# A change to a kernel

A Trainium2 kernel in raw Bass. Each change is traced through the code before it is run; then its result is given, and at the end why.

## The inputs

From the reference program:

~~~python
D_MODEL = 1024
BATCH = 1
SEQ = 256
DEPTH = 2
GRID_W = 64
CTX_LEN = 256
EPS = 1e-6
ROPE_BASE = 10000.0
F32 = jnp.float32
ML_HEADS = 4
ML_QK = 128
ML_V = 256
ML_CHUNK = 64
ML_QKW = ML_HEADS * ML_QK
ML_W = ML_HEADS * ML_V
SSD_HEADS = 16
SSD_P = 64
SSD_N = 64
SSD_GROUPS = 2
SSD_HPG = SSD_HEADS // SSD_GROUPS
SSD_CONV = 5
SSD_CHUNK = 64
SSD_W = SSD_HEADS * SSD_P
SSD_GN = SSD_GROUPS * SSD_N
SSD_XBC = SSD_W + 2 * SSD_GN
MLA_HEADS = 8
MLA_NOPE = 64
MLA_ROPE = 32
MLA_V = 64
MLA_Q_RANK = 384
MLA_KV_RANK = 256
MLA_SCALE = (MLA_NOPE + MLA_ROPE) ** -0.5
Q_BLOCK = 128
RW_HEADS = 16
RW_N = 64
RW_DECAY_RANK = 64
RW_A_RANK = 64
RW_GATE_RANK = 128
RW_W = RW_HEADS * RW_N
N_EXPERTS = 16
N_GROUPS = 4
EXPERTS_PER_GROUP = N_EXPERTS // N_GROUPS
TOP_K = 2
EXPERT_FF = 512
AB_SPLITS = (ML_QKW, ML_QKW, ML_W, ML_W, 2 * ML_HEADS, 2 * ML_HEADS, SSD_W, SSD_XBC, 2 * SSD_HEADS)
AB_IN = sum(AB_SPLITS)
AB_OUT = ML_W + SSD_W
MLA_IN = sum(MLA_SPLITS)
RW_IN = sum(RW_SPLITS)
~~~

The reference program's inputs, by name, type and shape:

~~~text
x: float32 [1, 256, 1024]
c: float32 [1, 1024]
ctx: float32 [1, 256, 1024]
c_ctx: float32 [1024]
w_mod: float32 [2, 1024, 6144]
b_mod: float32 [2, 6144]
norm_g: float32 [2, 4, 1024]
ab_w_in: float32 [1, 1024, 5424]
ab_w_out: float32 [1, 2048, 1024]
ml_i_bias: float32 [1, 2, 4]
ml_f_bias: float32 [1, 2, 4]
ml_norm: float32 [1, 1024]
ssd_conv_w: float32 [1, 5, 1280]
ssd_conv_b: float32 [1, 1280]
ssd_dt_bias: float32 [1, 2, 16]
ssd_a_log: float32 [1, 2, 16]
ssd_d: float32 [1, 16]
ssd_norm: float32 [1, 1024]
cd_w_in: float32 [1, 1024, 4128]
cd_w_out: float32 [1, 1536, 1024]
mla_qn: float32 [1, 384]
mla_w_uq: float32 [1, 384, 768]
mla_kvn: float32 [1, 256]
mla_w_ukv: float32 [1, 256, 1024]
rw_mu: float32 [1, 3456]
rw_w0: float32 [1, 2, 1024]
rw_w2: float32 [1, 2, 64, 1024]
rw_a0: float32 [1, 2, 1024]
rw_a2: float32 [1, 2, 64, 1024]
rw_g2: float32 [1, 128, 1024]
rw_kk: float32 [1, 1024]
rw_ka: float32 [1, 1024]
rw_rk: float32 [1, 16, 64]
rw_ln: float32 [1, 1024]
router_w: float32 [1024, 16]
router_bias: float32 [16]
exp_w_gate: float32 [2, 16, 1024, 512]
exp_w_up: float32 [2, 16, 1024, 512]
exp_w_down: float32 [2, 16, 512, 1024]
sh_w_gate: float32 [2, 1024, 512]
sh_w_up: float32 [2, 1024, 512]
sh_w_down: float32 [2, 512, 1024]
~~~

## The kernel

This version passes the check below. Parts that the changes do not touch are left out, as marked.

~~~python
from contextlib import ExitStack
import numpy as np
import concourse.bass as bass
from concourse import mybir
F32 = mybir.dt.float32
F32R = mybir.dt.float32r
ALU = mybir.AluOpType
ACT = mybir.ActivationFunctionType
AX = mybir.AxisListType
P = 128
D = 1024
KD = D // P
NC_, NL = 256, 256
T = NC_ + NL
# ... lines 15 to 19 left out
AH, NOPE, ROPE, AV = 8, 64, 32, 64
HD = NOPE + ROPE
# ... lines 22 to 24 left out
L = 64
# ... lines 26 to 43 left out
NVT = -(-NVEC // P)
# ... lines 45 to 48 left out
def constants():
# ... lines 50 to 59 left out
    for st, inc in (((s < t), (s <= t)), ((s > t), (s >= t))):
# ... lines 61 to 68 left out
    one = np.ones((P, 2, 8, L), np.float32)
# ... lines 70 to 72 left out
    rows = NL // 64
# ... lines 74 to 82 left out
        self.known, self.new, self.block = known, {}, 0
# ... lines 84 to 89 left out
    def tick(self, *labels):
        self.n += 1
        for label in map(self.steps.name, labels):
            self.steps.new[label] = [self.name, self.n]
        return 1
# ... lines 95 to 98 left out
    def wait_ge(self, sem, value):
        if sem is not None and self.waited.get(id(sem), 0) < value:
            self.waited[id(sem)] = value
            self.e.wait_ge(sem, value)
def program(nc, A, out, known):
    steps = Steps(known)
    with ExitStack() as ctx:
        def sb(name, shape):
            return ctx.enter_context(nc.sbuf_tensor(name, shape, F32))
        def semaphore(name):
            return ctx.enter_context(nc.semaphore(name))
        pe_done, act_done = semaphore("tensor_steps_done"), semaphore("scalar_steps_done")
        dve_done, pool_done = semaphore("vector_steps_done"), semaphore("gpsimd_steps_done")
        done = {"pe": pe_done, "act": act_done, "dve": dve_done, "pool": pool_done}
        pe, act, dve, pool = (Engine(n, s, steps) for n, s in done.items())
        sp = Engine("sp", None, steps)
        def at(label):
            name, value = steps.known.get(steps.name(label), (None, 0))
            return done.get(name), value
# ... lines 118 to 138 left out
        scratch = sb("scratch", [P, T])
# ... lines 140 to 144 left out
        with nc.sbuf_tensor("arena", [P, 35000], F32) as arena:
            pass
        ctx.enter_context(nc.sbuf_tensor("arena_for_experts", [P, PARTS], F32))
        parts = ctx.enter_context(nc.sbuf_tensor("parts", [P, 35000 - PARTS], F32R))
        banks = ctx.enter_context(nc.psum_tensor("banks", [P, 8, 512], F32))
        ps = [banks[:, i, :] for i in range(8)]
# ... lines 151 to 194 left out
        for n_, c_ in (("r", C_R), ("rk", C_RK), ("rv", C_RV)):
# ... lines 196 to 209 left out
        def stream_weights(last):
            while issued[0] <= min(last + NSLOT, len(pieces) - 1):
# ... lines 212 to 214 left out
                src, kt, n = pieces[i]
# ... lines 216 to 262 left out
        def mms(o, pairs, first=True, last=True):
# ... lines 264 to 276 left out
        def load_all():
            xin = region(0, TT, D)
            rows = region(4096, NVT, P)
            def sp_():
# ... lines 281 to 285 left out
                flat = {"norm_g": "l a (r p) -> (l a r) p", "b_mod": "l (r p) -> (l r) p", "c": "l (r p) -> (l r) p",
                        "c_ctx": "(r p) -> r p", "ssd_conv_w": "l a (r p) -> (l a r) p", "rw_w0": "l a (r p) -> (l a r) p",
                        "rw_a0": "l a (r p) -> (l a r) p", "rw_rk": "l (r q) n -> (l r) (q n)"}
                for n_, k_ in VEC_PARTS:
                    pat = flat.get(n_, "l (r p) -> (l r) p")
                    kw = {"q": 2} if n_ == "rw_rk" else {"p": P}
                    src = A[n_].rearrange(pat, **kw)
                    a0 = VEC[n_]
# ... lines 294 to 374 left out
        def modulation():
            rows = region(30000, 4, 512)
# ... lines 377 to 412 left out
        def rms_block(tag, src, n, cols, dim, use, sq_at, pool_=None, beside=None, sp_=None):
# ... lines 414 to 551 left out
        def scans(src, dst_f, dst_b, op, first):
            n = src[0].shape[0]
            unit = (ones if op == ALU.add else zeros)[0:n, 0:1]
            how = (ALU.mult, ALU.add) if op == ALU.add else (ALU.add, ALU.max)
# ... lines 556 to 801 left out
        def mlstm_out():
            sq = a_e.rearrange("p a b c -> p (a b) c")
            inv = a_q
            beside = Beside([0, 1, 2, 3, 4, 5], 4, [(0, 24, mod[:, 0:24])])
# ... lines 806 to 828 left out
        def ssd_prepare():
# ... lines 830 to 846 left out
            def read(e, copy, j):
                e.wait_ge(*at(("xt", j)))
                if j < 8:
                    tt, half = divmod(j, 2)
# ... lines 851 to 863 left out
        def ssd():
# ... lines 865 to 869 left out
            def pe_():
# ... lines 871 to 881 left out
                for it in range(n):
                    hd, d, p, hf = head(it)
                    if it + 2 < n:
                        expo(it + 2)
                    if hf == 0 and d == 0 and p >= 2:
                        pe.wait_ge(*at(("y read", p - 2)))
                    o = ps[4 + p % 2][64 * hf:64 * hf + 64]
                    for k, (s, spans) in enumerate(SPAN[d]):
                        pe.wait_ge(*at(("W", it, s)))
# ... lines 891 to 904 left out
            def dve_():
# ... lines 906 to 912 left out
                for it in range(n):
                    hd, d, p, hf = head(it)
                    if it + 1 < n:
                        mask(it + 1)
                    for s, spans in SPAN[d]:
                        dve.wait_ge(*at(("E", it, s)))
                        for c0, c1 in spans:
                            e = weights_of[it % 3][:, s, c0:c1]
                            nc.vector.scalar_tensor_tensor(
                                e, e, c_dt[:, s, d * SSH + hd:d * SSH + hd + 1], a_cb[:, hd // 8, s, c0:c1],
                                ALU.mult, ALU.mult).then_inc(dve_done, dve.tick(("W", it, s)))
# ... lines 924 to 938 left out
        def out_projection(l, mix, kt, c0, y, high_at, low_at, w_at):
# ... lines 940 to 961 left out
            def act_():
                def split_high(t):
# ... lines 964 to 966 left out
                    nc.scalar.activation(w_high[:, t % 2], landed(t), ACT.Copy).then_inc(act_done, act.tick(("w high", t)))
                split_high(0)
                split_high(1)
                for k in range(kt):
                    nc.scalar.activation(mix_high[:, k, :], mix[:, k, :], ACT.Copy).then_inc(act_done, act.tick(("mix high", k)))
# ... lines 972 to 977 left out
            def dve_():
# ... lines 979 to 981 left out
                for j in range(8):
                    dve.wait_ge(*at(("op", j)))
                    nc.vector.tensor_copy(y[:, j, c0:T], ps[j][:, 0:T - c0]).then_inc(dve_done, dve.tick(("op", "read", j)))
            block(pe_, act_, dve_, pool_, last=("out", l, 3))
        def out_projection_whole(l, mix, kt, c0, y):
# ... lines 987 to 993 left out
            def act_():
                for j in range(0, 8, 2):
                    act.wait_ge(*at(("op", j)))
                    nc.scalar.activation(y[:, j, c0:T], ps[j][:, 0:n], ACT.Copy).then_inc(act_done, act.tick(("op", "read", j)))
            def dve_():
                for j in range(1, 8, 2):
                    dve.wait_ge(*at(("op", j)))
                    nc.vector.tensor_copy(y[:, j, c0:T], ps[j][:, 0:n]).then_inc(dve_done, dve.tick(("op", "read", j)))
# ... lines 1002 to 1011 left out
        m_table = region(10168, 96).bitcast(mybir.dt.uint32)
        m_xt = region(8560, 2, KD, 2 * BLOCK)
        m_th = region(9584, 2, 2, 2 * BLOCK)
        m_vtok = region(4096, TT, D)
# ... lines 1016 to 1022 stand in the diff
        def moe_block(l, c0):
            n, nt, nb = T - c0, (T - c0) // P, n_blocks(l)
            in_place = [len(range(p, nb, 3)) for p in range(3)]
            first_of = [sum(in_place[:p]) for p in range(3)]
            ng = (nb + 1) // 2
            y0, x0, w0 = moe_blocks_before[0], x_pairs_before[0], list(loads_before)
# ... lines 1029 to 1034 left out
            def expert_weights(place, k):
                x = ring[:, (piece_at[("sh", l, 0)] + k) % NSLOT, :] if place == 2 else rooms[place][:, SLOT * k:SLOT * k + SLOT]
                return x.rearrange("p (k n) -> p k n", k=(8, 8, 4)[k])
# ... lines 1038 to 1048 left out
            sums, roots = m_t[:, 1600:1600 + nt], m_t[:, 1604:1604 + nt]
            aff, sel, rank, mask, weight, gates, slot1, late = range(8)
            lower, number, block_no = m_rc[:, 0:16].rearrange("p (i j) -> p i j", i=4), m_rc[:, 16:32], m_rc[:, 32:80]
            limits = m_rc[:, 80:80 + n // BLOCK - 1]
            slots = slot_ids.rearrange("p (t a) -> p t a", t=TT)
# ... lines 1054 to 1093 stand in the diff
            def pe_():
                for t in range(nt):
                    c = slice(c0 + t * P, c0 + t * P + P)
                    mms(ps[0][:, t * NE:(t + 1) * NE], [(m_v[:, k, c], m_rw[:, k, :]) for k in range(KD)]).then_inc(pe_done, pe.tick("logits"))
                for j in range(2 * nt):
                    t, half = divmod(j, 2)
# ... lines 1100 to 1124 left out
                for d in range(2 * nt):
                    t, half = divmod(d, 2)
# ... lines 1127 to 1134 left out
                    mms(ps[2 + d % 5], [(m_silu[:, k, t * P:(t + 1) * P], w[:, k, 512 * half:512 * half + 512]) for k in range(4)]).then_inc(
# ... lines 1136 to 1147 left out
                for t in range(nt):
                    pe.wait_ge(*at(("y scaled", t)))
                    for k in range(KD):
                        at_ = 256 * (k % 2) + P * (t % 2)
# ... lines 1152 to 1159 left out
            def turn_x(g):
                pe.wait_ge(x_landed[(x0 + g) % 2], 32 * ((x0 + g) // 2 + 1))
                pe.wait_ge(*at("positions used"))
                pe.wait_ge(*at(("x out", g - 1)))
                for k in range(KD):
                    m = nc.tensor.transpose(ps[7][:, k * 64:(k + 1) * 64], m_x[0:64, g % 2, k * P:(k + 1) * P], ident[0:64, 0:64])
# ... lines 1166 to 1173 stand in the diff
                for k in range(4 * part, 4 * part + 4):
                    x = m_xt[:, g % 2, k, BLOCK * (i % 2):BLOCK * (i % 2) + BLOCK]
                    for half in range(2):
# ... lines 1177 to 1184 stand in the diff
                pe.wait_ge(*at(("hidden out", i - 1)))
                for c in range(2):
                    m = nc.tensor.transpose(ps[2][:, c * 64:(c + 1) * 64], m_hid[0:64, c * P:(c + 1) * P], ident[0:64, 0:64])
                m.then_inc(pe_done, pe.tick(("hidden turned", i)))
            def down(i):
# ... lines 1190 to 1192 left out
                pe.wait_ge(down_landed[p], 16 * (w0[p] + i // 3 + 1))
                w = expert_weights(p, 2)
                for k in range(4):
                    half, c = divmod(k, 2)
# ... lines 1197 to 1200 left out
                m.then_inc(pe_done, pe.tick(("down", i)))
            def act_():
                act.wait_ge(*at("logits"))
                nc.scalar.activation(t16[aff], ps[0][:, 0:NE * nt].rearrange("p (t g e) -> p t g e", t=nt, g=4), ACT.Sigmoid).then_inc(act_done, act.tick("affinities"))
                for j in range(0, 2 * nt, 2):
                    act.wait_ge(*at(("tokens", j)))
                    nc.scalar.activation(m_vtok[:, j // 2, 0:512], ps[1 + j % 5], ACT.Copy).then_inc(act_done, act.tick(("tokens out", j)))
# ... lines 1208 to 1210 left out
                def load_x(g):
                    for j in range(2):
                        nc.scalar.dma_start(m_x[BLOCK * j:BLOCK * j + BLOCK, g % 2, :], x_sorted[rows_of(min(2 * g + j, nb - 1)), :]).then_inc(
# ... lines 1214 to 1218 left out
                def x_out(g):
                    act.wait_ge(*at(("x turned", g)))
                    act.wait_ge(*at(("gate up", 2 * g - 3)))
                    nc.scalar.activation(m_xt[:, g % 2].rearrange("p k t -> p (k t)"), ps[7], ACT.Copy).then_inc(act_done, act.tick(("x out", g)))
# ... lines 1223 to 1229 left out
                for i in range(nb + 2):
                    if i >= 2:
                        store_y(i - 2)
                    if i < nb:
                        act.wait_ge(*at(("gate up", i)))
# ... lines 1235 to 1241 left out
                for t in range(nt):
# ... lines 1243 to 1245 left out
                    nc.scalar.activation(roots[:, t:t + 1], sums[:, t:t + 1], ACT.Sqrt, bias=epsc[:], scale=1.0 / D).then_inc(act_done, act.tick(("y root", t)))
# ... lines 1247 to 1273 left out
            def route_slots():
# ... lines 1275 to 1294 left out
                used, expert, new = block_row[:, 0, :], block_row[:, 0, :], block_row[:, 1, :]
# ... lines 1296 to 1308 left out
            def dve_():
                one = nc.vector.scalar_tensor_tensor
# ... lines 1311 to 1324 left out
                for i in range(nb + 1):
                    if i > 0:
                        dve.wait_ge(*at(("hidden turned", i - 1)))
                        dve.wait_ge(*at(("down", i - 3)))
# ... lines 1329 to 1407 left out
        def project_mla():
# ... lines 1409 to 1419 left out
            def pool_():
# ... lines 1421 to 1424 left out
                for k in range(3):
                    dst = n_uqs[:, k, :].rearrange("p (h r) -> p h r", h=AH)
                    src = n_uq[:, k, :].rearrange("p (h x) -> p h x", h=AH)[:, :, NOPE:HD]
# ... lines 1428 to 1456 left out
        def attention_heads():
# ... lines 1458 to 1468 left out
            def dve_():
                for hd in range(AH):
                    dve.wait_ge(*at(("ah", 2 * hd)))
                    o, t = ps[(2 * hd) % 8], tmp[r, hd % 2, 0:NL]
                    one = nc.vector.scalar_tensor_tensor
# ... lines 1474 to 1489 left out
        def attention():
            n = 2 * AH
            neg, total, inv = n_stat[:, 0], n_stat[:, 1], n_stat[:, 2]
            def pe_():
# ... lines 1494 to 1498 left out
                for j in range(n):
# ... lines 1500 to 1509 left out
                    if hd % 2 == 0 and jt == 0:
                        pe.wait_ge(*at(("att read", hd // 2 - 2)))
                    rows = slice(64 * (hd % 2), 64 * (hd % 2) + 64)
                    mms(ps[4 + (hd // 2) % 2][rows, jt * P:(jt + 1) * P], [(n_vt[:, s, hd * AV:(hd + 1) * AV], n_pt[:, j % 2, s * P:(s + 1) * P]) for s in range(TT)]).then_inc(pe_done, pe.tick(("O", j)))
            def dve_():
                for j in range(n):
# ... lines 1516 to 1520 left out
                    if j % 4 == 3:
                        dve.wait_ge(*at(("O", j)))
                        nc.vector.tensor_copy(b_att[:, j // 4, :], ps[4 + (j // 4) % 2][:, 0:NL]).then_inc(dve_done, dve.tick(("att read", j // 4)))
            def act_():
                def turn(j):
                    act.wait_ge(*at(("turned", j)))
                    act.wait_ge(*at(("O", j - 2)))
                    nc.scalar.activation(n_pt[:, j % 2, :], ps[2 + j % 2], ACT.Copy).then_inc(act_done, act.tick(("PT", j)))
# ... lines 1529 to 1535 left out
        def project_rwkv():
# ... lines 1537 to 1565 left out
            def act_():
                def split_high(j):
# ... lines 1568 to 1570 left out
                    nc.scalar.activation(w_high[:, j % 2], landed(j), ACT.Copy).then_inc(act_done, act.tick(("w high", j)))
                split_high(0)
                split_high(1)
                for k in range(KD):
                    nc.scalar.activation(u_high[:, k, :], b_u[:, k, :], ACT.Copy).then_inc(act_done, act.tick(("u high", k)))
                for j, (_, _, dst, _) in enumerate(jobs):
# ... lines 1577 to 1581 left out
                    nc.scalar.activation(raw[:, j % 2, s, 1:257], ps[j % 8].rearrange("p (s t) -> p s t", s=2)[:, s],
                                                  ACT.Copy).then_inc(act_done, act.tick(("rw", "read", j)))
# ... lines 1584 to 1586 left out
            def dve_():
# ... lines 1588 to 1591 left out
                for j, (_, _, dst, m) in enumerate(jobs):
                    dve.wait_ge(*at(("rw", "read", j)))
# ... lines 1594 to 1596 left out
                    one = nc.vector.scalar_tensor_tensor
# ... lines 1598 to 1617 left out
        def key_norms():
# ... lines 1619 to 1647 left out
            def pool_():
                make_pick(pick)
                nc.gpsimd.memset(b_y, 0.0).then_inc(pool_done, pool.tick())
                for d in range(2):
                    nc.gpsimd.memset(st[d]["S"], 0.0).then_inc(pool_done, pool.tick())
            block(pe_, act_, dve_, pool_)
        ringflat = ring[:].rearrange("p s n -> p (s n)")
        def staging(d):
            def at(i):
                a = 512 * i
                flat = arena[:, 24064 + a:24064 + a + 8 * L] if d == 0 else ringflat[:, a:a + 8 * L]
                return flat.rearrange("p (h t) -> p h t", t=L)
# ... lines 1660 to 1667 stand in the diff
        natural = ("a", "b", "k", "r", "S", "Y1", "Y", "z", "za")
        banks_taken, bank_user = [0], [{}, {}]
        def rwkv_round(n, main, front):
            seg, i = main or (None, None)
            next_seg, j = front or (None, None)
            now = [dict(s, a=s[f"a{n % 2}"], r=s[f"r{n % 2}"], end=s[f"end{n % 2}"], sw=s[f"a{1 - n % 2}"], G=s[f"r{1 - n % 2}"],
                        Pexc=s[f"a{1 - n % 2}"], Pinc=s[f"r{1 - n % 2}"], next_a=s[f"a{1 - n % 2}"], next_r=s[f"r{1 - n % 2}"],
                        next_end=s[f"end{1 - n % 2}"]) for s in st]
            bank_no = {}
            def at_(label):
                return at((n,) + label)
# ... lines 1679 to 1685 stand in the diff
                c = first_column(seg, j, d) - base
                return x[:, :, c:c + L]
            def half(d, hf, n_):
                x = hf if d == 0 or n_ in natural else 1 - hf
# ... lines 1690 to 1702 stand in the diff
                        m = nc.tensor.matmul(view(d, n_)[half(d, hf, n_), p, :], now[d][a][rows, p, :], now[d][b][rows, p, :],
                                             start=q == 0, stop=q == len(pairs) - 1)
                    return m
                four = (0, 0), (1, 1), (0, 1), (1, 0)
                def both(n_, pairs):
                    for p in range(8):
# ... lines 1709 to 1714 stand in the diff
                            m = head(n_, pairs, d, p, hf)
                    m.then_inc(pe_done, pe.tick((n, n_ + " product", d)))
                def turned(n_, x):
                    for p in range(8):
                        for d, hf in four:
                            rows = slice(64 * hf, 64 * hf + 64)
                            m = nc.tensor.matmul(view(d, n_)[half(d, hf, n_), p, :], x[d][rows, p, :], ident[rows, rows], start=True, stop=True)
                    m.then_inc(pe_done, pe.tick((n, n_ + " product", 0), (n, n_ + " product", 1)))
                def low_rank(n_, w, x):
                    for p in range(8):
                        for d, hf in ((0, 0), (1, 1), (0, 1), (1, 0)):
                            rows, c = slice(64 * d, 64 * d + 64), first_column(next_seg, j, d)
                            m = nc.tensor.matmul(view(d, n_)[64 * hf:64 * hf + 64, p, :], w[rows, p * P + 64 * hf:p * P + 64 * hf + 64],
                                                 x[rows, c:c + L], start=True, stop=True)
                    m.then_inc(pe_done, pe.tick((n, n_ + " product", 0), (n, n_ + " product", 1)))
                def ready(n_, d, *labels):
                    bank_free(n_, d)
                    for label in labels:
                        pe.wait_ge(*at_((label, d)))
                if main:
                    take_bank("X")
                    for d in range(2):
                        bank_free("X", d)
                        pe.wait_ge(*at_last(("a", d)))
                        pe.wait_ge(*at_last(("b", d)))
                    both("X", [("b", "a")])
                    take_bank("bt")
# ... lines 1742 to 1751 stand in the diff
                        pe.wait_ge(*at_last(("k", d)))
                    turned("kt", [s["k"] for s in st])
                    take_bank("AK")
                    for d in range(2):
                        bank_free("AK", d)
# ... lines 1757 to 1770 left out
                if seg == 1:
                    take_bank("RB")
                    for d in range(2):
                        bank_free("RB", d)
# ... lines 1775 to 1788 stand in the diff
                        each("D4t", [("D2", "D2t")], d)
                    take_bank("vt")
                    for d in range(2):
                        bank_free("vt", d)
                    turned("vt", [chunk(b_v, seg, i, d) for d in range(2)])
                    take_bank("T4")
                    for d in range(2):
                        ready("T4", d, "T2", "D4t")
                        each("T4", [("D4t", "T")], d)
                    take_bank("D8t")
# ... lines 1799 to 1809 stand in the diff
                        bank_free("za", d)
                    low_rank("za", b_a2, b_al)
                if seg == 1:
                    take_bank("RK")
# ... lines 1814 to 1816 left out
                if main:
# ... lines 1818 to 1825 left out
                    take_bank("N")
                    for d in range(2):
                        ready("N", d, "T8", "Ot")
                        each("N", [("Ot", "T")], d)
                    take_bank("V1")
# ... lines 1831 to 1853 stand in the diff
                        ready("S", d, "U", "bt", "kt")
                    both("S", [("bt", "U"), ("kt", "vt")])
                if seg == 1:
                    take_bank("Y")
                    for d in range(2):
                        ready("Y", d, "RB", "RK")
                    both("Y", [("U", "RB"), ("vt", "RK")])
            def act_round():
                def fn(d, label, o, x, f=ACT.Copy, **kw):
                    nc.scalar.activation(o, x, f, **kw).then_inc(act_done, act.tick((n, label, d)))
                def copied(n_, d):
# ... lines 1865 to 1870 stand in the diff
                    for p in range(8):
                        m = nc.scalar.activation(x[:, p, :], view(d, n_)[:, p, :], ACT.Tanh, scale=0.5,
                                                 bias=half_bias[:, i, 8 * d + p:8 * d + p + 1])
                    m.then_inc(act_done, act.tick((n, n_ + " read", d), (n, "tanh " + n_, d)))
                    act.wait_ge(*at_(("tanh " + n_, d)))
                    fn(d, label, x, x, scale=0.5, bias=0.5)
                def decays(d):
                    s = now[d]
                    act.wait_ge(*at_(("G-sw", d)))
                    fn(d, "Pinv", s["Pinv"], s["G"], ACT.Exp, scale=LWC)
                    fn(d, "Pinc", s["Pinc"], s["G"], ACT.Exp, scale=-LWC)
                    fn(d, "Pexc", s["Pexc"], s["Pexc"], ACT.Exp, scale=-LWC)
                if main:
# ... lines 1884 to 1889 stand in the diff
                    for d in range(2):
                        copied("D2t", d)
                if front:
                    for d in range(2):
                        squashed("z", d, "sw", "sw", 0)
                if main:
                    for d in range(2):
                        copied("D4", d)
                    for d in range(2):
                        copied("D4t", d)
                    for d in range(2):
                        copied("vt", d)
                if front:
                    decays(0)
                if main:
                    for d in range(2):
                        copied("D8t", d)
                if front:
                    decays(1)
# ... lines 1909 to 1917 stand in the diff
                    dve.step(ins, *[(n, n_, d) for n_ in names])
                def mask(d, k):
                    return b_rmask[:, d, k, :].unsqueeze(1).to_broadcast([P, 8, L])
                def masked(n_, source, d, k, *names):
                    dve.wait_ge(*at_((source + " product", d)))
                    go(vmul(now[d][n_], view(d, source), mask(d, k)), d, n_, *names)
                def scan_decay(d):
                    s = now[d]
                    dve.wait_ge(*at_(("sw", d)))
                    flat = [x.rearrange("p h t -> p (h t)") for x in (s["G"], b_restart[:, d].rearrange(
                        "p (h t) -> p h t", t=L), s["sw"])]
                    if d:
                        flat = [x[:, ::-1] for x in flat]
                    go(v.tensor_tensor_scan(flat[0], flat[1], flat[2], 0.0, ALU.mult, ALU.add), d, "G")
                    go(vsub(s["Pexc"], s["G"], s["sw"]), d, "G-sw")
                def add_power(n_, d):
                    s = now[d]
                    dve.wait_ge(*at_((n_ + " product", d)))
                    go(vadd(s["T"], s["T"], view(d, n_)), d, n_, n_ + " read")
                def substituted(n_, d):
                    s = now[d]
# ... lines 1939 to 1944 stand in the diff
                    for d in range(2):
                        masked("Dt", "Xt", d, 4)
                    for d in range(2):
                        masked("Ot", "Xt", d, 5, "Xt read")
                    for d in range(2):
                        masked("AK", "AK", d, 0, "AK read")
                    for d in range(2):
                        go(vadd(now[d]["T"], now[d]["D"], stackid[:].unsqueeze(1).to_broadcast([P, 8, L])), d, "T1")
                    if seg == 1:
                        for d in range(2):
# ... lines 1955 to 1960 left out
                if main:
# ... lines 1962 to 1966 left out
                    for d in range(2):
                        s = now[d]
                        dve.wait_ge(*at_(("W1", d)))
                        dve.wait_ge(*at_(("W product", d)))
# ... lines 1971 to 1976 stand in the diff
                        dve.wait_ge(*at_(("Pexc", d)))
                        go(v.scalar_tensor_tensor(s["next_a"], s["Pexc"], -1.0, chunk(b_kk, next_seg, j, d), ALU.mult, ALU.mult), d, "a")
                        go(v.tensor_copy(s["next_end"], s["Pinc"][:, :, (L - 1) * (1 - d)]), d, "end")
                    for d in range(2):
                        s = now[d]
                        dve.wait_ge(*at_(("A kk", d)))
# ... lines 1983 to 1987 left out
                if seg == 1:
                    for d in range(2):
                        dve.wait_ge(*at_(("Y1 product", d)))
                        y = chunk(b_y, 1, i, d, NC_)
                        go(vadd(y, y, view(d, "Y1")), d, "Y1 read")
                if front:
# ... lines 1994 to 1997 left out
                    for d in range(2):
                        s = now[d]
                        dve.wait_ge(*at_(("t k", d)))
                        go(vmul(s["k"], s["t"], s["Pinv"]), d, "k")
                if main:
                    for d in range(2):
                        s = now[d]
                        end = s["end"].unsqueeze(2).to_broadcast([P, 8, L])
                        dve.wait_ge(*at_(("S product", d)))
                        go(vadd(s["S"], s["S"], view(d, "S")), d, "S read")
                        go(vmul(s["S"], s["S"], end), d, "S")
                    if seg == 1:
                        for d in range(2):
                            dve.wait_ge(*at_(("Y product", d)))
                            y = chunk(b_y, 1, i, d, NC_)
                            go(vadd(y, y, view(d, "Y")), d, "Y read")
            def pool_round():
                def go(ins, d, label):
                    pool.step(ins, (n, label, d))
# ... lines 2017 to 2020 left out
                if main:
                    pool.wait_ge(*at_(("RK product" if seg == 1 else "AK product", 1)))
                for d in range(2):
                    pool.wait_ge(*at_(("A", d)))
# ... lines 2025 to 2049 left out
        def rwkv_out():
            asum, bonus, sq = (region(24064 + 2048 * i, KD, NL) for i in range(3))
            root, pick = region(30208, NL, rows=16), region(30464, 30)
            def pe_():
# ... lines 2054 to 2064 left out
                for f in range(KD):
# ... lines 2066 to 2072 left out
                    mms(ps[3 + f % 3][:, 0:NL], [(b_g2[:, f * P:(f + 1) * P], b_gl)]).then_inc(pe_done, pe.tick(("gate", f)))
# ... lines 2074 to 2084 left out
            def dve_():
                one = nc.vector.scalar_tensor_tensor
# ... lines 2087 to 2096 left out
                for f in range(KD):
# ... lines 2098 to 2101 left out
                    dve.wait_ge(*at(("gate", f)))
# ... lines 2103 to 2107 left out
        def write_out():
# ... lines 2109 to 2117 left out
            def dve_():
                for j in range(4):
                    dve.wait_ge(*at(("turned", j)))
                    nc.vector.tensor_copy(o[:, j // 2, 512 * (j % 2):512 * (j % 2) + 512], ps[j]).then_inc(dve_done, dve.tick(("copied", j)))
            def sp_():
                for tt in range(2):
                    sp.wait_ge(*at(("copied", 2 * tt + 1)))
                    nc.sync.dma_start(out[0, tt * P:(tt + 1) * P, :], o[:, tt, :]).then_inc(output_written, 16)
                sp.wait_ge(output_written, 32)
# ... lines 2127 to 2176 left out
~~~

## The check

Each version is built for the chip and then run in the instruction-level simulator with its race detector on. The run must end, and the outputs must be finite and agree with the reference within bounds. A version can fail by a data race, a semaphore race, a deadlock, NaN or inf, wrong values, a read of memory that it has not written, or a refusal by the build. The simulator fills memory that was never written with NaN and refuses most reads of bytes that still belong to an earlier tile. The race detector takes semaphore waits and drains, with what follows from them, as order. Queue order serves between TensorE's matmuls and transposes, except in the row-tile case below; on another engine it does not order a compute instruction's write after an earlier compute instruction's read, whatever the distance. It also counts as data races, when nothing orders them, two engines on one PSUM bank and 32-partition quadrant, reads included; two matmuls from different row tiles of one tiling mode into one bank and quadrant; and two Pool instructions in which different Q7 cores both read or both write the same 16 partitions, the cores being counted from each operand's start partition. A wait on an engine's compute instruction covers its earlier compute instructions. Most reads of SBUF or PSUM bytes last written under another tensor's name are refused, padding included.

## Change 1, to the kernel above

~~~diff
--- before.py
+++ after.py
@@ -1016,7 +1016,7 @@
         m_silu = region(18616, 4, T)
         m_yg = region(10424, TT, 2, D)
         rooms = region(22712, 3 * SLOT), region(10424, 3 * SLOT)
-        gate_up_landed = [semaphore(f"gate_up_landed_{i}") for i in range(3)]
+        half_landed = [[semaphore(f"gate_up_half_{h}_landed_{i}") for i in range(3)] for h in range(2)]
         down_landed = [semaphore(f"down_landed_{i}") for i in range(3)]
         loads_before = [0, 0, 0]
         moe_blocks_before, x_pairs_before = [0], [0]
@@ -1054,40 +1054,44 @@
             slot_gates = slot_gate[:].rearrange("p (t a) -> p t a", t=TT)
             slot_rows = tiny[:, 8, :, 0:2]
             def sp_():
-                def load_part(i, k, expert, new=None):
-                    p = i % 3
-                    how = {} if new is None else {"cond": new}
-                    src = A[("exp_w_gate", "exp_w_up", "exp_w_down")[k]][l, bass.ds(expert, 1) if i else slice(0, 1)]
-                    nc.sync.dma_start(expert_weights(p, k), src.rearrange("o (k p) n -> p (o k) n", p=P), **how).then_inc(
-                        down_landed[p] if k == 2 else gate_up_landed[p], 16)
                 def number_at(b):
                     return nc.sync.value_load(m_table[0:1, b:b + 1], min_val=0, max_val=NE - 1)
-                for k in range(3):
-                    load_part(0, k, None)
+                def of_expert(name, i, expert):
+                    return A[name][l, bass.ds(expert, 1) if i else slice(0, 1)].rearrange("o (k p) n -> p (o k) n", p=P)
+                def load_half(i, h, expert, **how):
+                    p, k = i % 3, slice(4 * h, 4 * h + 4)
+                    nc.sync.dma_start(expert_weights(p, 0)[:, k, :], of_expert("exp_w_gate", i, expert)[:, k, :], **how).then_inc(half_landed[h][p], 16)
+                    nc.sync.dma_start(expert_weights(p, 1)[:, k, :], of_expert("exp_w_up", i, expert)[:, k, :], **how).then_inc(half_landed[h][p], 16)
+                def load_down(i, expert, **how):
+                    nc.sync.dma_start(expert_weights(i % 3, 2), of_expert("exp_w_down", i, expert), **how).then_inc(down_landed[i % 3], 16)
+                load_half(0, 0, None)
+                load_half(0, 1, None)
+                load_down(0, None)
                 sp.wait_ge(*at("block table"))
                 second, third = number_at(block_of(1)), number_at(block_of(2))
-                load_part(1, 0, second)
-                load_part(1, 1, second)
+                load_half(1, 0, second)
+                load_half(1, 1, second)
                 for k in range(2):
                     sp.wait_ge(*at(("let go", piece_at[("sh", l, k)])))
-                    load_part(2, k, third)
+                load_half(2, 0, third)
+                load_half(2, 1, third)
                 sp.wait_ge(*at(("let go", piece_at[("sh", l, 2)])))
-                load_part(1, 2, second)
-                load_part(2, 2, third)
-                def load_down(i, expert, new):
-                    sp.wait_ge(*at(("down", i - 3)))
-                    load_part(i, 2, expert, new)
+                load_down(1, second)
+                load_down(2, third)
                 for i in range(3, nb):
                     b = block_of(i)
                     expert = number_at(b)
                     new = nc.sync.value_load(m_table[0:1, 48 + b:49 + b], min_val=0, max_val=1)
+                    sp.wait_ge(*at(("first half", i - 3)))
+                    load_half(i, 0, expert, cond=new)
                     sp.wait_ge(*at(("gate up", i - 3)))
-                    load_part(i, 0, expert, new)
-                    load_part(i, 1, expert, new)
+                    load_half(i, 1, expert, cond=new)
                     if i > 3:
-                        load_down(i - 1, *before)
-                    before = expert, new
-                load_down(nb - 1, *before)
+                        sp.wait_ge(*at(("down", i - 4)))
+                        load_down(i - 1, before, cond=before_new)
+                    before, before_new = expert, new
+                sp.wait_ge(*at(("down", nb - 4)))
+                load_down(nb - 1, before, cond=before_new)
                 if issued[0] < len(pieces):
                     sp.wait_ge(*at(("down", max(range(2, nb, 3)))))
                     stream_weights(issued[0] - 1)
@@ -1166,8 +1170,8 @@
                 m.then_inc(pe_done, pe.tick(("x turned", g)))
             def gate_up(i, part):
                 p, g, o = i % 3, i // 2, ps[i % 2]
+                pe.wait_ge(half_landed[part][p], 32 * (w0[p] + i // 3 + 1))
                 if part == 0:
-                    pe.wait_ge(gate_up_landed[p], 32 * (w0[p] + i // 3 + 1))
                     pe.wait_ge(*at(("x out", g)))
                     pe.wait_ge(*at(("hidden", i - 2)))
                 up, gate = expert_weights(p, 1), expert_weights(p, 0)
@@ -1177,8 +1181,7 @@
                         c, r = slice(256 * half, 256 * half + 256), BLOCK * half
                         nc.tensor.matmul(o[r:r + BLOCK, 0:256], x, up[:, k, c], start=k == 0, stop=k == KD - 1)
                         m = nc.tensor.matmul(o[64 + r:64 + r + BLOCK, 0:256], x, gate[:, k, c], start=k == 0, stop=k == KD - 1)
-                if part == 1:
-                    m.then_inc(pe_done, pe.tick(("gate up", i)))
+                m.then_inc(pe_done, pe.tick(("gate up" if part else "first half", i)))
             def turn_hidden(i):
                 pe.wait_ge(*at(("hidden", i)))
                 pe.wait_ge(*at(("shared out", 2 * nt - 1)))
@@ -1660,8 +1663,18 @@
             s = {n_: at(i) for i, n_ in enumerate(
                 ("a0", "a1", "r0", "r1", "vt", "Ot", "RB", "RK", "D", "Dt", "D2", "D2t", "T", "S", "A", "t", "Pinv", "AK", "bt", "kt"))}
             s.update(b=s["A"], k=s["t"])
-            s.update(D4=s["D"], D4t=s["Dt"], D8t=s["D2t"], W=s["Dt"], N=s["D"], V1=s["D2"], V2=s["D2t"], V3=s["Dt"], U=s["D2t"])
-            flat = arena[:, 34304:34320] if d == 0 else ringflat[:, 11776:11792]
+            s.update(D4=s["D"], D4t=s["Dt"], D8t=s["D2t"], V1=s["D2"], V2=s["D2t"], V3=s["Dt"], U=s["D2t"])
+            s["W"] = (scratch[:] if d == 0 else arena[:, 0:512]).rearrange("p (h t) -> p h t", t=L)
+            s["N"] = ringflat[:, 10240 + 1024 * d:11264 + 1024 * d].rearrange("p (h t) -> p h t", t=2 * L)
+            place = {n_: i for i, n_ in enumerate(("a0", "a1", "r0", "r1", "vt", "Ot", "RB", "RK", "D", "Dt", "D2", "D2t", "T", "S", "A"))}
+            def beside(x, y):
+                a, b = 512 * place[x], 512 * place[y]
+                flat = arena[:, 24064 + a:] if d == 0 else ringflat[:, a:]
+                return flat[:, 0:2 * (b - a)].rearrange("p (s h t) -> p h s t", s=2, t=L) if b - a == 512 else \
+                    flat[:, 0:2 * (b - a)].rearrange("p (s x) -> p s x", s=2)[:, :, 0:512].rearrange("p s (h t) -> p h s t", t=L)
+            s["T D2"] = beside("D2", "T")
+            s["S b"] = beside("S", "A")
+            flat = arena[:, 34304 + 16 * d:34320 + 16 * d]
             s["end0"], s["end1"] = flat[:, 0:8], flat[:, 8:16]
             return s
         st = [staging(0), staging(1)]
@@ -1679,7 +1692,11 @@
             def at_last(label):
                 return at((n - 1,) + label)
             def view(d, n_):
-                return ps[4 * d + bank_no[n_]].rearrange("p (h t) -> p h t", t=L)
+                i, side = bank_no[n_]
+                if side is None:
+                    return ps[4 * d + i].rearrange("p (h t) -> p h t", t=L)
+                pair = banks[:, 4 * d + i:4 * d + i + 2, :].rearrange("p b (h s t) -> p (b h) s t", s=2, t=L)
+                return pair if side == 2 else pair[:, :, side, :]
             def first_column(seg, j, d):
                 return seg * 256 + (j * L if d == 0 else 192 - j * L)
             def chunk(x, seg, j, d, base=0):
@@ -1690,13 +1707,20 @@
                 return slice(64 * x, 64 * x + 64)
             def pe_round():
                 def take_bank(n_):
-                    bank_no[n_] = banks_taken[0] % 4
+                    bank_no[n_] = banks_taken[0] % 4, None
                     banks_taken[0] += 1
-                def bank_free(n_, d):
-                    if bank_no[n_] in bank_user[d]:
-                        m, user = bank_user[d][bank_no[n_]]
-                        pe.wait_ge(*at((m, user + " read", d)))
-                    bank_user[d][bank_no[n_]] = (n, n_)
+                def take_pair(n_, left, right):
+                    if banks_taken[0] % 4 == 3:
+                        banks_taken[0] += 1
+                    i = banks_taken[0] % 4
+                    banks_taken[0] += 2
+                    bank_no[n_], bank_no[left], bank_no[right] = (i, 2), (i, 0), (i, 1)
+                def bank_free(n_, d, *users):
+                    i, side = bank_no[n_]
+                    for b in (i, i + 1) if side == 2 else (i,):
+                        for m, user in bank_user[d].get(b, ()):
+                            pe.wait_ge(*at((m, user + " read", d)))
+                        bank_user[d][b] = tuple((n, u) for u in users or (n_,))
                 def head(n_, pairs, d, p, hf):
                     for q, (a, b) in enumerate(pairs):
                         rows = half(d, hf, a)
@@ -1709,6 +1733,24 @@
                         for d, hf in four:
                             m = head(n_, pairs, d, p, hf)
                     m.then_inc(pe_done, pe.tick((n, n_ + " product", 0), (n, n_ + " product", 1)))
+                def both_wide(n_, a, b, left, right):
+                    for p in range(8):
+                        for d, hf in four:
+                            rows = half(d, hf, a)
+                            m = nc.tensor.matmul(view(d, n_)[half(d, hf, left), p, :, :], now[d][a][rows, p, :], now[d][b][rows, p, :, :],
+                                                 start=True, stop=True)
+                    m.then_inc(pe_done, pe.tick(*[(n, x + " product", d) for x in (left, right) for d in range(2)]))
+                def each_wide(n_, a, b, left, right, d):
+                    for p in range(8):
+                        for hf in range(2):
+                            rows = half(d, hf, a)
+                            m = nc.tensor.matmul(view(d, n_)[half(d, hf, left), p, :, :], now[d][a][rows, p, :], now[d][b][rows, p, :, :],
+                                                 start=True, stop=True)
+                    m.then_inc(pe_done, pe.tick((n, left + " product", d), (n, right + " product", d)))
+                def with_n(n_, x, d):
+                    for p in range(8):
+                        m = nc.tensor.matmul(view(d, n_)[:, p, :], now[d]["N"][:, p, :], now[d][x][:, p, :], start=True, stop=True)
+                    m.then_inc(pe_done, pe.tick((n, n_ + " product", d)))
                 def each(n_, pairs, d):
                     for p in range(8):
                         for hf in range(2):
@@ -1742,10 +1784,11 @@
                     for d in range(2):
                         bank_free("bt", d)
                     turned("bt", [s["b"] for s in st])
-                    take_bank("Xt")
-                    for d in range(2):
-                        bank_free("Xt", d)
-                    both("Xt", [("a", "b")])
+                    take_pair("W1 Xt", "W1", "Xt")
+                    for d in range(2):
+                        bank_free("W1 Xt", d, "W1", "Xt")
+                        pe.wait_ge(*at_last(("S", d)))
+                    both_wide("W1 Xt", "a", "S b", "W1", "Xt")
                     take_bank("kt")
                     for d in range(2):
                         bank_free("kt", d)
@@ -1775,14 +1818,12 @@
                         pe.wait_ge(*at_last(("r", d)))
                     both("RB", [("b", "r")])
                 if main:
-                    take_bank("T2")
-                    for d in range(2):
-                        ready("T2", d, "T1", "D2", "D2t")
-                        each("T2", [("D2t", "T")], d)
-                    take_bank("D4")
-                    for d in range(2):
-                        ready("D4", d)
-                        each("D4", [("D2t", "D2")], d)
+                    take_pair("D4 T2", "D4", "T2")
+                    for d in range(2):
+                        bank_free("D4 T2", d, "D4", "T2")
+                        for label in ("T1", "D2", "D2t"):
+                            pe.wait_ge(*at_((label, d)))
+                        each_wide("D4 T2", "D2t", "T D2", "D4", "T2", d)
                     take_bank("D4t")
                     for d in range(2):
                         ready("D4t", d)
@@ -1799,11 +1840,6 @@
                     for d in range(2):
                         ready("D8t", d, "D4")
                         each("D8t", [("D4", "D4t")], d)
-                    take_bank("W1")
-                    for d in range(2):
-                        bank_free("W1", d)
-                        pe.wait_ge(*at_last(("S", d)))
-                    both("W1", [("a", "S")])
                 if front:
                     take_bank("za")
                     for d in range(2):
@@ -1831,23 +1867,17 @@
                     for d in range(2):
                         ready("V1", d, "W")
                         each("V1", [("T", "W")], d)
-                    take_bank("V2")
-                    for d in range(2):
-                        ready("V2", d, "V1", "N")
-                        each("V2", [("N", "V1")], d)
-                    take_bank("V3")
-                    for d in range(2):
-                        ready("V3", d, "V2")
-                        each("V3", [("N", "V2")], d)
-                    take_bank("U")
-                    for d in range(2):
-                        ready("U", d, "V3")
-                        each("U", [("N", "V3")], d)
                 if seg == 1:
                     take_bank("Y1")
                     for d in range(2):
                         bank_free("Y1", d)
                     both("Y1", [("S", "r")])
+                if main:
+                    for one, x, ready_ in (("V2", "V1", ("V1", "N", "N right")), ("V3", "V2", ("V2",)), ("U", "V3", ("V3",))):
+                        take_bank(one)
+                        for d in range(2):
+                            ready(one, d, *ready_)
+                            with_n(one, x, d)
                 if main:
                     take_bank("S")
                     for d in range(2):
@@ -1865,6 +1895,12 @@
                     act.wait_ge(*at_((n_ + " product", d)))
                     nc.scalar.activation(now[d]["W" if n_ == "W1" else n_], view(d, n_), ACT.Copy).then_inc(
                         act_done, act.tick((n, n_, d), (n, n_ + " read", d)))
+                def copied_n(d):
+                    act.wait_ge(*at_(("N product", d)))
+                    act.wait_ge(*at((0, "N zero", d)))
+                    nc.scalar.activation(now[d]["N"][0:64, :, 0:L], view(d, "N")[0:64], ACT.Copy).then_inc(act_done, act.tick((n, "N", d)))
+                    nc.scalar.activation(now[d]["N"][64:128, :, L:2 * L], view(d, "N")[64:128], ACT.Copy).then_inc(
+                        act_done, act.tick((n, "N right", d), (n, "N read", d)))
                 def squashed(n_, d, dst, label, i):
                     x = now[d][dst]
                     act.wait_ge(*at_((n_ + " product", d)))
@@ -1884,6 +1920,8 @@
                     for d in range(2):
                         copied("bt", d)
                     for d in range(2):
+                        copied("W1", d)
+                    for d in range(2):
                         copied("kt", d)
                     for d in range(2):
                         copied("D2", d)
@@ -1909,9 +1947,9 @@
                     for d in range(2):
                         squashed("za", d, "A", "A", 1)
                 if main:
-                    for n_ in ("W1", "N", "V1"):
-                        for d in range(2):
-                            copied(n_, d)
+                    copied_n(0)
+                    for d in range(2):
+                        copied("V1", d)
             def dve_round():
                 v = nc.vector
                 def go(ins, d, *names):
@@ -1939,6 +1977,9 @@
                     dve.wait_ge(*at_(("V1", d)))
                     dve.wait_ge(*at_((n_ + " product", d)))
                     go(vadd(s[n_], view(d, n_), s["V1"]), d, n_, n_ + " read")
+                if not main:
+                    for d in range(2):
+                        go(v.memset(st[d]["N"], 0.0), d, "N zero")
                 if main:
                     for d in range(2):
                         masked("D", "X", d, 2, "X read")
@@ -1971,6 +2012,10 @@
                         go(vadd(s["W"], s["W"], view(d, "W")), d, "W", "W read")
                     for d in range(2):
                         add_power("T8", d)
+                    s = now[1]
+                    dve.wait_ge(*at_(("N product", 1)))
+                    go(v.tensor_copy(s["N"][0:64, :, 0:L], view(1, "N")[0:64]), 1, "N")
+                    go(v.tensor_copy(s["N"][64:128, :, L:2 * L], view(1, "N")[64:128]), 1, "N right", "N read")
                 if front:
                     for d in range(2):
                         s = now[d]
~~~

### Trace

1. The hunks in order.
- MoE semaphores: three `gate_up_landed` become six `half_landed[h][p]`.
- MoE `sp_`: gate and up weights load as halves k 0..3 and 4..7. The second halves wait on "gate up", the first halves on a new "first half", and the down loads are regrouped.
- MoE `gate_up`: waits `half_landed[part][p]` and ticks after both parts.
- `staging`: W moves to `scratch` (d=0) and `arena[:, 0:512]` (d=1). N moves to `ringflat` 10240..12288 and doubles in width. The combined operands "T D2" and "S b" appear, and the ends move to `arena` 34304..34336.
- `view`, `take_pair`, `bank_free`: two adjacent PSUM banks hold two products interleaved by 64 columns.
- New PE helpers `both_wide`, `each_wide`, `with_n`. W1 joins Xt, D4 joins T2, and V2, V3, U use a block-diagonal N.
- ACT: W1 is copied between bt and kt; `copied_n` takes N for d=0.
- DVE: zeroes N in the round without main, and copies N for d=1.

2. MoE counts. `load_half(i, h, ...)` issues two DMAs of 16 on `half_landed[h][p]`, so each half gains 32. PE waits `32 * (w0[p] + i // 3 + 1)`: i=0 gives 32 and i=3 gives 64 when w0 is 0. Could the DMAs of i=3 fill the count for i=0? They are issued after `("first half", 0)`, whose matmuls follow the wait for 32. For h=1 they follow `("gate up", 0)`. The Trainium skill's page on DMA bandwidth and descriptors says that only the full count shows all data landed, and the full 32 is waited for. Closed.

3. MoE overwrites. `load_half(3, 0)` writes k 0..3 of gate and up in place 0. The last reader is `gate_up(0, 0)`, whose range is `range(4 * part, 4 * part + 4)`, that is 0..3. The tick "first half" is on its last matmul. `load_half(2, ...)` now stands after both "let go" waits, stricter than one at a time. Closed.

4. Down loads. At i=4, `sp.wait_ge(*at(("down", 0)))` precedes `load_down(3, before, ...)`, with `before` set at i=3. The last load waits `("down", nb - 4)` for block nb-1. Both are the same distances as the removed `("down", i - 3)`. Shapes: `[:, k, :]` of [128, 8, 512] gives [128, 4, 512] on both sides. No new wait cycle arises, since "first half" is earlier than "gate up".

5. Staging geometry. There are 20 entries of 512, so d=0 covers arena 24064..34304 and d=1 ring 0..10240. N for d=1 ends at 11264+1024 = 12288. `rooms` is `region(22712, 3 * SLOT)` and reaches 35000 if SLOT is 4096, and expert weights use three ring slots, so 12288 columns exist. The ends finish at 34336, below 35000. What else lives in `arena[:, 0:512]` and `scratch` during the rounds is in lines left out.

6. Combined operands. S is place 13 and A (which is b) is 14, distance 512: s=0 is S, s=1 is b. D2 is place 10 and T is 12, distance 1024: `"p (s x) -> p s x"` with s=2, cut to 512, gives D2 then T. Products: `a` with (S, b) gives W1 left and Xt right; `D2t` with (D2, T) gives D4 left and T2 right. These match the removed pairs. Halves: W1, Xt, D4 and T2 are not in `natural`, so d=1 uses 1-hf in each. Closed.

7. PSUM layout of a pair. `"p b (h s t) -> p (b h) s t"` with s=2, t=64 gives h=4 per bank. Head p lies in bank i + p//4, and 128 fp32 columns stay inside one bank. `take_pair` skips when the count mod 4 is 3, so i+1 is at most 3. Row tiles: for d=0, hf=0 has rows 0..63 into partitions 0..63 and hf=1 rows 64..127 into 64..127. For d=1 the two cross, but each quadrant still sees one row tile. Closed.

8. Order of W1. It needs S of the previous round, and `pe.wait_ge(*at_last(("S", d)))` stands before `both_wide`. DVE of round n-1 needs nothing from PE of round n for that, so no cycle. The ACT write of W in round n follows the W1 product, which follows V1 of round n-1 on PE, the last reader of W. `bank_free` later waits "W1 read" and "Xt read" for both banks. Closed.

9. Who reads a pair? Left and right are not in separate banks: banks i and i+1 each hold four heads of W1 and four of Xt. W1 is read by ACT through `copied("W1", d)`: `act.wait_ge(*at_((n_ + " product", d)))`, then the activation from `view(d, n_)` over all 128 partitions. Xt is read by DVE through `masked("Dt", "Xt", d, 4)` and `masked("Ot", "Xt", d, 5, "Xt read")`: `dve.wait_ge(*at_((source + " product", d)))`, then `vmul(now[d][n_], view(d, source), mask(d, k))`, again over all 128 partitions.
Is one ordered after the other? `both_wide` ticks once for "W1 product" and "Xt product" of both directions, so one increment releases both engines. ACT has bt in front of W1, waiting only on a PE product. DVE has D in front of Dt, waiting only on the X product. The DVE list D, Dt, Ot, AK, T1 shows no wait on an ACT step before Xt is read. ACT likewise has no wait on "Xt read" before W1.
The two reads therefore touch the same bank and quadrants with nothing ordering them. The Trainium skill's PSUM page says colliding reads of two engines in one bank and quadrant raise the collision error, even at disjoint columns. The check also counts reads.

10. The removed code gave W1 and Xt a bank each, each with one reading engine. Only the pairing puts two readers on one bank. The second pair has the same shape: ACT reads D4 with `copied("D4", d)`, while DVE takes T2 by `add_power` after "T2 product". The lines around that T2 call are left out, so it stays only likely.

11. N. `v.memset(st[d]["N"], 0.0)` runs in the round without main. `copied_n` waits `at((0, "N zero", d))`, which uses `at` and hence label (0, "N zero", d), fitting if that round is number 0. ACT then fills rows 0..63 columns 0..63 and rows 64..127 columns 64..127 of each head. `with_n` contracts 128 rows against block-diagonal weights, giving the two 64-row products. For d=1 DVE alone reads the N bank and for d=0 ACT alone, so there is no shared bank there. V2 waits "N" and "N right". Closed.

12. Weighing. The MoE halves, operand views, W lifetime and N zeroing close. The W1/Xt bank is shared by unordered ACT and DVE reads in every main round, released by one increment and independent of values. The D4/T2 pair is a probable second case. The values themselves would be right. The forecast is a data race as a PSUM bank conflict, first met in the first main RWKV round.

Verdict before the run: it fails with a data race (chance of passing: 5 in 100).

### Result

The version failed with a data race.

~~~text
PsumBankConflict: PSUM bank conflict (core 0): Activation READ(banks) and the earlier DVE READ(banks) both use PSUM bank 0, partitions 0-31, and nothing orders them: the earlier instruction is DVE instruction #994 and engine Activation is only synchronized with DVE instructions through #989.
Prior Instruction I-19823 : DVE TensorTensor wait:S[tensor_steps_done]>=649 out=[dt.float32@arena_set+28672:[[35000, 128], [1, 512]]] in=[dt.float32@banks_set+64:[[4096, 128], [128, 8], [1, 64]], dt.float32@arena_set+768:[[35000, 128], [0, 8], [1, 64]]] op=AluOpType.mult  update:S[vector_steps_done]++1
Current Instruction I-19121 : ACT Activation wait:S[tensor_steps_done]>=649 out=[dt.float32@scratch_set:[[512, 128], [1, 512]]] in=[dt.float32@banks_set:[[4096, 128], [128, 8], [1, 64]], 0, 1, 0] func=ActivationFunctionType.Copy  update:S[scalar_steps_done]++1
~~~

## Trying a fix

Step 9 found it: Activation I-19121 copies W1 from bank 0 to `scratch`, DVE I-19823 (#994) masks Xt at +64, both only after `tensor_steps_done` 649. The repair tried here orders both reads in each direction. Step 10's D4/T2 pair needs the same.

~~~diff
--- before.py
+++ after.py
@@ -1894,4 +1894,6 @@
                 def copied(n_, d):
                     act.wait_ge(*at_((n_ + " product", d)))
+                    if n_ == "W1":
+                        act.wait_ge(*at_(("Xt read", d)))
                     nc.scalar.activation(now[d]["W" if n_ == "W1" else n_], view(d, n_), ACT.Copy).then_inc(
                         act_done, act.tick((n, n_, d), (n, n_ + " read", d)))
@@ -1972,4 +1974,6 @@
                     s = now[d]
                     dve.wait_ge(*at_((n_ + " product", d)))
+                    if n_ == "T2":
+                        dve.wait_ge(*at_(("D4 read", d)))
                     go(vadd(s["T"], s["T"], view(d, n_)), d, n_, n_ + " read")
                 def substituted(n_, d):
~~~

ACT reads W1 after "Xt read", the last DVE read of that pair; DVE needs only the X and Xt products for it. DVE reads T2 after "D4 read", and ACT needs nothing from T2 before D4, so no wait cycle shows. The left-out place of the T2 call, the new homes of W and N in left-out layouts, and faults hidden behind the first one remain the risk, moderate against a closed cause. Chance of passing: 77 in 100.

The patched version passed the check.

The run confirms that with the two waits the simulator finds no fault; the patched version was not run on a chip. The patch cures the fault and keeps both pairs. It gives up the overlap of the two readers within each pair. "D4/T2 pair needs the same" rests on a left-out call, the one that reads T2, and no run tested that wait alone.

## Why change 1 failed

The rule comes from the check: two engines on one PSUM bank and 32-partition quadrant need an order, reads included. A shared producer wait gives none between its readers. Before the change W1 and Xt had a bank each, with one reading engine, and that protected these lines.

On a chip the results would be at risk when the reads overlap (not run).

The trace in hindsight. The forecast was right, and step 9 decided it.

Step 7 is false in part: "For d=1 the two cross" holds for W1/Xt, since `a` is in `natural`. For D4/T2 both `D2t` and D4 give 1-hf, so nothing crosses; each quadrant still has one row tile.

Step 10's second case, D4/T2, stays likely. The message does not name it, and the patched version orders it together with the first pair, so no run shows it alone.

Step 5 rested on an assumed SLOT and left-out users of `scratch` and `arena[:, 0:512]`; step 11 assumed the round number is 0. The passing run of the patched version shows no fault from either in the simulator.

To carry over. When a change packs two PSUM products into shared banks, list the engine that reads each product and, where two engines read the same bank and 32-partition quadrant, look for an order between their reads, because disjoint columns and a common producer wait do not order two reads.
